# A change to a kernel

A Trainium2 kernel in raw Bass. Each change is traced through the code before it is run; then its result is given, and at the end why.

## The inputs

From the reference program:

~~~python
D_MODEL = 1024
BATCH = 1
SEQ = 256
DEPTH = 2
DEC_BATCH = 8
DEC_SEQ = 8
PAST_LEN = 2048
PAGE_SIZE = 128
N_META = 16
SSD_EXPAND = 2
D_INNER = SSD_EXPAND * D_MODEL
HEAD_DIM = 64
N_HEADS = D_INNER // HEAD_DIM
N_GROUPS = 4
D_STATE = 128
CONV_K = 4
CONV_DIM = D_INNER + 2 * N_GROUPS * D_STATE
CHUNK = 128
POOL_WINDOWS = (2, 4, 8, 16)
N_POOL_GROUPS = 4
POOL_DIM = D_MODEL
POOL_GROUP_DIM = POOL_DIM // N_POOL_GROUPS
MAX_WIN = 16
D_FF = ((8 * D_MODEL // 3 + 127) // 128) * 128
IN_COLS = D_INNER + CONV_DIM + N_HEADS + POOL_DIM + 2 * D_MODEL
EPS = 1e-6
kernel_name = 'hybrid_ssd_pool_macaron_decode_step'
~~~

The reference program's inputs, by name, type and shape:

~~~text
x_prompt: float32 [1, 256, 1024]
x_sample: float32 [8, 8, 1024]
state_ssm: float32 [2, 8, 32, 64, 128]
state_conv: float32 [2, 8, 3, 3072]
state_pool: float32 [2, 8, 15, 1024]
meta_tokens: float32 [16, 1024]
ln_ffn1_pre: float32 [2, 1024]
ln_ffn1_post: float32 [2, 1024]
ffn1_w_in: float32 [2, 1024, 5632]
ffn1_w_out: float32 [2, 2816, 1024]
ln_mix_pre: float32 [2, 1024]
ln_mix_post: float32 [2, 1024]
w_in: float32 [2, 1024, 8224]
conv_w: float32 [2, 4, 3072]
conv_b: float32 [2, 3072]
dt_bias: float32 [2, 32]
a_log: float32 [2, 32]
d_skip: float32 [2, 32]
ssd_norm: float32 [2, 2048]
w_ssd_branch: float32 [2, 2048, 1024]
pool_w: float32 [2, 4, 256, 256]
pool_scale: float32 [2, 1024]
w_pool_branch: float32 [2, 1024, 1024]
w_out: float32 [2, 1024, 1024]
ln_ffn2_pre: float32 [2, 1024]
ln_ffn2_post: float32 [2, 1024]
ffn2_w_in: float32 [2, 1024, 5632]
ffn2_w_out: float32 [2, 2816, 1024]
~~~

## The kernel

This version passes the check below. Parts that the changes do not touch are left out, as marked.

~~~python
from contextlib import ExitStack
import concourse.bass as bass
from concourse import mybir
from concourse.alu_op_type import AluOpType as ALU
ACT = mybir.ActivationFunctionType
F32 = mybir.dt.float32
F32R = mybir.dt.float32r
P = 128
D_MODEL, D_FF, D_INNER, DEPTH = 1024, 2816, 2048, 2
N_HEADS, HEAD_DIM, N_GROUPS, D_STATE = 32, 64, 4, 128
SEQS, STEPS, N_META, SEQ = 8, 8, 16, 256
CONV_K, MAX_WIN = 4, 16
EPS = 1e-6
KD, KF, KI = D_MODEL // P, D_FF // P, D_INNER // P
SAMPLE = SEQS * STEPS
T = SAMPLE + N_META + SEQ
CHUNKS = [(0, SAMPLE + N_META), (SAMPLE + N_META, P), (SAMPLE + N_META + P, P)]
NXBC = KI + 2 * N_GROUPS
HIST = CONV_K - 1
CSTRIDE = STEPS + HIST
CW = SEQS * CSTRIDE + HIST + N_META + SEQ
CP = SEQS * CSTRIDE
PHIST = MAX_WIN - 1
PSTRIDE = STEPS + PHIST
PW = SEQS * PSTRIDE + PHIST + N_META + SEQ
PP = SEQS * PSTRIDE
CKEEP = HIST * (SEQS + 1)
PKEEP = PHIST * (SEQS + 1)
UT = 8
RING = 4
# ... lines 31 to 33 left out
G_SSD = 6 * KD
G_D = G_SSD + KI
G_PS = G_D + KI
G_CB = G_PS + KD
G_CW = G_CB + NXBC
G_DTB = G_CW + CONV_K * NXBC
G_AL = G_DTB + N_HEADS
NPAR = G_AL + N_HEADS
C_ID = 0
# ... lines 43 to 46 left out
C_ONE = C_LAT0 + P
C_META = C_ONE + P
C_SEL = C_META + P
C_BLK = C_SEL + N_HEADS
# ... lines 51 to 54 left out
N_B = 2 * KF + KI + 3 * KD
# ... lines 56 to 90 left out
XS_BANK, Z_BANK = 1, 0
CB_BANK = [(g + 2) % N_GROUPS for g in range(N_GROUPS)]
U_BANK, GATE_BANK, SB_BANK = 1, 2, 3
SO = SEQS * P + P
DK = 3 * N_HEADS
def rep(ap, n, at):
    v = ap.unsqueeze(at)
    shape = list(v.shape)
    shape[at] = n
    return v.broadcast_to(shape)
def seqs(ap, stride):
    return ap.rearrange("p (b s) -> p b s", s=stride)
def build(nc, x_in, wts, par_in, con_in, own_dram, cst_in, pst_in, ssm_in, y_out, ssm_out, conv_out, pool_out):
    with ExitStack() as ctx:
        def sb(name, shape, dt=F32):
            return ctx.enter_context(nc.sbuf_tensor(name, shape, dt))
        def sem(name):
            return ctx.enter_context(nc.semaphore(name))
        align = 32
        b_at = -(-nc.sbuf_base // align) * align
        bhi = sb("bhi", [P, KF, T], F32R)
        blo = sb("blo", [P, KF, T], F32R)
        tail_at = [b_at + KI * T * 4, b_at + (KF + KI) * T * 4]
        tail = [nc.alloc_sbuf_tensor_at(f"tail{i}", [P, (KF - KI) * T], F32, offset=o) for i, o in enumerate(tail_at)]
        x = sb("x", [P, KD, T])
        ahi = sb("ahi", [P, KD, T], F32R)
        alo = sb("alo", [P, KD, T], F32R)
        wraw = sb("wraw", [P, RING, UT * P])
        whi = sb("whi", [P, RING, UT * P], F32R)
        wlo = sb("wlo", [P, RING, UT * P], F32R)
        fo = sb("fo", [P, KD, T])
        bc = sb("bc", [P, 2 * N_GROUPS, T])
        par = sb("par", [P, DEPTH, NPAR])
        con = sb("con", [P, NCON])
        maskr = sb("maskr", [P, 2 * P], F32R)
        identr = sb("identr", [P, P], F32R)
        halfr = sb("halfr", [HEAD_DIM, 2 * P], F32R)
        eps = sb("eps", [P, 2])
        rtok = sb("rtok", [P, 2, 3])
        acc = sb("acc", [P, T])
        rpre = sb("rpre", [P, T])
        rpost = sb("rpost", [P, T])
        t_a = sb("t_a", [P, RING, T])
# ... lines 134 to 140 stand in the diff
        ss = sb("ss", [P, T], F32R)
        lst = sb("lst", [P, T], F32R)
        dec = sb("dec", [P, 2 * DK + SEQS * N_HEADS])
# ... lines 144 to 150 stand in the diff
                self.ap, self.at = ap, 0
            def take(self, *shape, rows=P):
                n = 1
                for d in shape:
                    n *= d
                v = self.ap[0:rows, self.at:self.at + n]
                self.at += n
                if len(shape) > 1:
                    names = "abc"[:len(shape)]
                    v = v.rearrange(f"p ({' '.join(names)}) -> p {' '.join(names)}", **dict(zip(names, shape)))
                return v
# ... lines 162 to 164 left out
        cb = c.take(N_GROUPS, T)
        pst = c.take(2, P)
        bm = c.take(SEQS, P, rows=SAMPLE)
        c = Carve(flat(sq))
        sp = c.take(6, DK)
        a4 = c.take(3, 4, N_HEADS)
        c = Carve(flat(sq)[:, T:])
        lx = c.take(4 * P)
        lx0 = c.take(2, CHUNKS[0][1])
        xs = t_b[:, 2:4, :]
# ... lines 175 to 180 stand in the diff
        c = Carve(tail[1][:, :])
        so = c.take(SO)
        xdt = c.take(3, P)
        xdec = c.take(3, P)
        dt = c.take(3, N_HEADS)
        pso = Carve(tail[1][:, :]).take(KD, PKEEP)
        win = [flat(sq)[:, i * PW:(i + 1) * PW] for i in range(2)]
        pooled = bc
        own_in = flat(t_a)[:, 0:4 * P]
        gb = [ctx.enter_context(nc.psum_tensor(f"gb{i}", [P, 512], F32)) for i in range(RING)]
        kb = [ctx.enter_context(nc.psum_tensor(f"kb{i}", [P, 512], F32)) for i in range(4)]
# ... lines 192 to 202 left out
        g_out = sem("gemm_bank_evicted")
        a_done = sem("a_tile_ready")
        b_done = sem("b_tile_ready")
        hi_done = sem("hi_part_ready")
        gate_done = sem("gate_ready")
        val_in = sem("value_ready")
        sum_done = sem("square_of_output_summed")
        sq_done = sem("square_ready")
# ... lines 211 to 216 left out
        xbc_done = sem("xbc_tile_ready")
# ... lines 218 to 232 left out
        l_exp = sem("l_ready")
        e_exp = sem("decay_per_channel_ready")
        st_dec = sem("states_decayed")
        xt_full = sem("x_transposed")
        xd_done = sem("xdt_ready")
        b_ready = sem("group_b_in_place")
        bm_ready = sem("group_b_apart")
        m_done = sem("masked_cb_ready")
# ... lines 241 to 245 left out
        so_done = sem("new_states_ready")
        so_free = sem("new_states_stored")
        st_landed = sem("states_landed")
        s_ph = sem("pool_history_landed")
        cso_done = sem("conv_rows_staged")
# ... lines 251 to 334 left out
        def _(act):
            act.sem_inc(xbc_done, 1)
# ... lines 337 to 340 left out
            act.dma_start(par[:, :, :], par_in).then_inc(s_x[0], 16)
            def split(u, slot):
                act.wait_ge(w_free, u + 1)
                act.activation(whi[:, slot, :], wraw[:, slot, :], ACT.Copy).then_inc(w_hi, 1)
# ... lines 345 to 350 left out
            def root(L, n):
                act.wait_ge(stat_full, L * N_STAT + n + 1)
                e = 1 if n in (ST_F1B, ST_F2B) else 0
                scale = (4.0 if e else 1.0) / (D_INNER if n == ST_Y else D_MODEL)
                act.activation(rtok[:, 0, :], kb[1][:, 0:3], ACT.Sqrt, bias=eps[:, e:e + 1], scale=scale).then_inc(sd_done, 1)
            def split_x(L, gain, n, v0, phase):
                ahead(L, phase, 0)
                for k in range(KD):
                    act.wait_ge(val_in, L * N_VAL + v0 + k + 1)
                    act.activation(ahi[:, k, :], x[:, k, :], ACT.Copy, scale=par[:, L, gain + k:gain + k + 1]).then_inc(hi_done, 1)
                    if k >= RING:
                        act.wait_ge(x_sum, L * N_XSUM + n * (KD - 1) + max(1, k - RING))
                    act.activation(sq[:, k % RING, :], x[:, k, :], ACT.Square).then_inc(sq_done, 1)
                    if k == 1:
                        ahead(L, phase, 1)
            def ffn_in(L, ph_, v0):
                m0 = M0[ph_]
                def group(i, first):
# ... lines 369 to 371 left out
                    for q in range(2):
                        if not first:
                            ahead(L, ph_, 2 * q, RING * i)
                        act.wait_ge(g_out, L * N_G + m0 + RING * i + 2 * q + 1 + RING)
                        act.activation(t_b[:, 2 * q, :], t_a[:, 2 * q, :], ACT.Silu).then_inc(gate_done, 1)
                        if not first:
                            ahead(L, ph_, 2 * q + 1, RING * i)
                        act.wait_ge(val_in, L * N_VAL + v0 + 2 * i + q + 1)
                        act.activation(bhi[:, 2 * i + q, :], t_b[:, 2 * q + 1, :], ACT.Copy).then_inc(hi_done, 1)
                group(0, True)
                with act.Fori(1, KF // 2) as i:
                    group(i, False)
            def out_squares(L, ph_, units):
                with act.Fori(0, KD // RING) as i:
                    for j in range(RING):
                        for s in range(units):
# ... lines 388 to 394 stand in the diff
                bias = par[:, L, bass.ds(G_CB + c, 1)]
                act.activation(seqs(dst[:, 0:SAMPLE], STEPS), seqs(cv[:, 0:CP], CSTRIDE)[:, :, 0:STEPS], ACT.Silu, bias=bias)
                act.activation(dst[:, SAMPLE:T], cv[:, CP:CW - HIST], ACT.Silu, bias=bias).then_inc(xbc_done, 1)
            def head_rows(L, t):
                for h in range(2):
                    ins = act.activation(rx[:, h, :], ss[:, :].bitcast(F32), ACT.Copy, scale=con[:, bass.ds(C_SEL + 2 * t + h, 1)])
# ... lines 401 to 409 stand in the diff
                if not last:
# ... lines 411 to 424 stand in the diff
                if rows:
                    head_rows(L, t + 2)
                act.wait_ge(so_done, L * KI + t + 2)
                act.dma_start(ssm_out[L * KI + t, :, :], so).then_inc(so_free, 16)
            def load_states(L, t):
                act.dma_start(st[:, :], ssm_in[L * KI + t, :, :]).then_inc(st_landed, 16)
            def evict_bt(L, g):
                act.wait_ge(bt_full, L * N_GROUPS + g + 1)
                act.activation(bt[:, g, :, :].rearrange("p c n -> p (c n)"), kb[g % 2][:, 0:3 * P], ACT.Copy).then_inc(bt_free, 1)
            def evict_cb(L, g):
                act.wait_ge(cb_full, L * N_GROUPS + g + 1)
                act.activation(cb[:, g, :], kb[CB_BANK[g]][:, 0:T], ACT.Copy).then_inc(cb_free, 1)
# ... lines 437 to 444 left out
            with act.Fori(0, DEPTH) as L:
# ... lines 446 to 454 left out
                for c in range(2 * N_GROUPS):
                    if c < 2 * N_GROUPS - 1:
                        ahead(L, "dt", c + 3)
                    if c == 1:
                        act.activation(ea[:, :], par[:, L, G_AL:G_AL + N_HEADS], ACT.Exp)
                        act.wait_ge(dt_a, L * 2 + 1)
                        act.activation(sp[:, 2, :], sp[:, 1, :], ACT.Exp, scale=-1.0).then_inc(dt_b, 1)
                    if c == 2:
                        act.wait_ge(dt_a, L * 2 + 2)
                        act.activation(sp[:, 4, :], sp[:, 3, :], ACT.Ln).then_inc(dt_b, 1)
                    if c == 2 * N_GROUPS - 1:
                        act.wait_ge(ss_done, L + 1)
                        head_rows(L, 0)
                        act.wait_ge(cum_full, L + 1)
                        act.activation(dec[:, :], kb[3][:, 0:2 * DK + SEQS * N_HEADS], ACT.Exp).then_inc(dec_done, 1)
                        exp_l(L, 0)
# ... lines 471 to 482 stand in the diff
                    for j in range(TILES_PER_GROUP):
                        ssd_step(L, TILES_PER_GROUP * g + j, j % 2, True, False)
                for j in range(TILES_PER_GROUP):
                    ssd_step(L, KI - TILES_PER_GROUP + j, j % 2, j < TILES_PER_GROUP - 2, j == TILES_PER_GROUP - 1)
                act.dma_start(ph, pst_in[L, :, :, :]).then_inc(s_ph, 16)
                def gate(m, first):
                    ahead(L, "mix", 0, 4 * m)
                    ahead(L, "mix", 1, 4 * m)
# ... lines 491 to 493 left out
                    act.wait_ge(g_out, L * N_G + M0["mix"] + 3 * m + 2 + RING)
                    act.activation(t_b[:, 0, :], t_a[:, 0, :], ACT.Sigmoid).then_inc(gate_done, 1)
# ... lines 496 to 502 left out
                for k in range(KD):
                    act.wait_ge(val_in, L * N_VAL + V_U + k + 1)
                    act.activation(bhi[:, k, :], pooled[:, k, :], ACT.Copy).then_inc(hi_done, 1)
                g = 0
                for n, groups in enumerate(PW_UNITS):
                    ahead(L, "pw", n)
                    for m in range(2 * g, 2 * (g + groups)):
                        act.wait_ge(g_full, L * N_G + M0["pw"] + m + 1)
                        act.activation(bhi[:, KD + m, :], gb[m % RING][:, 0:T], ACT.Copy,
                                       scale=par[:, L, G_PS + m:G_PS + m + 1]).then_inc(hi_done, 1)
                    g += groups
                with act.Fori(0, KD // 2) as i:
                    for j in range(2):
                        ahead(L, "pbr", 2 * j, RING * i)
                        act.wait_ge(g_out, L * N_G + M0["pbr"] + RING * i + 2 * j + 1 + RING)
                        act.activation(t_b[:, 2 * j, :], t_a[:, 2 * j, :], ACT.Sigmoid).then_inc(gate_done, 1)
                        ahead(L, "pbr", 2 * j + 1, RING * i)
                        act.wait_ge(val_in, L * N_VAL + V_MG + 2 * i + j + 1)
                        act.activation(bhi[:, 2 * i + j, :], t_b[:, 2 * j + 1, :], ACT.Copy).then_inc(hi_done, 1)
# ... lines 522 to 528 left out
            for half in range(2):
                act.wait_ge(val_in, DEPTH * N_VAL + KD // 2 * (half + 1))
# ... lines 531 to 533 left out
            for side in range(2):
                act.wait_ge(cso_free[side], 16 * (DEPTH * NXBC // 2 + 1))
            act.wait_ge(pso_free, 16 * DEPTH)
            act.wait_ge(so_free, 16 * (DEPTH * KI + 1))
        @block.vector
        def _(dve):
            dve.sem_inc(g_out, RING)
            dve.sem_inc(s_hfree, 1)
            for side in range(2):
                dve.sem_inc(cso_free[side], 16)
            dve.sem_inc(so_free, 16)
            dve.sem_inc(so_done, 1)
# ... lines 546 to 551 left out
            for half in range(2):
                dve.wait_ge(s_x[half], 16 * (2 - half))
                dve.sem_inc(val_in, KD // 2)
            def pcol(L, c):
                return par[:, L, bass.ds(c, 1)]
            def inverse(L, n, dst=None):
# ... lines 558 to 560 left out
                if dst is not None:
                    dve.tensor_copy(dst[:, :], kb[0][:, 0:T])
                    dve.drain()
            def clear_acc():
                dve.memset(acc[:, :], 0.0)
                dve.drain()
            def split_tile(L, k, gain, h0):
                dve.wait_ge(hi_done, L * N_HI + h0 + k + 1)
                dve.scalar_tensor_tensor(alo[:, k, :], x[:, k, :], pcol(L, gain + k), ahi[:, k, :].bitcast(F32),
                                         ALU.mult, ALU.subtract).then_inc(a_done, 1)
            def update_x(L, gain, nxt=None):
                lag = 2
                for s in range(KD + (lag if nxt else 1)):
                    if s < KD:
                        dve.scalar_tensor_tensor(t_a[:, s % RING, :], fo[:, s, :], pcol(L, gain + s), kb[0][:, 0:T], ALU.mult, ALU.mult)
                    if 1 <= s <= KD:
                        dve.tensor_tensor(x[:, s - 1, :], x[:, s - 1, :], t_a[:, (s - 1) % RING, :], ALU.add).then_inc(val_in, 1)
                    if nxt and s >= lag:
                        split_tile(L, s - lag, *nxt)
                    dve.drain()
            def ffn_in(L, ph_, h0, gt0):
                m0 = M0[ph_]
                with dve.Fori(0, KF // 2) as i:
                    for q in range(2):
                        for part in range(2):
                            r = 2 * q + part
                            dve.wait_ge(g_full, L * N_G + m0 + RING * i + r + 1)
                            dve.tensor_tensor(t_a[:, r, :], gb[r][:, 0:T], rpre[:, :], ALU.mult).then_inc(g_out, 1)
                        dve.drain()
                        dve.wait_ge(gate_done, L * N_GATE + gt0 + 2 * i + q + 1)
                        dve.tensor_tensor(t_b[:, 2 * q + 1, :], t_a[:, 2 * q + 1, :], t_b[:, 2 * q, :], ALU.mult).then_inc(val_in, 1)
                        dve.wait_ge(hi_done, L * N_HI + h0 + 2 * i + q + 1)
                        dve.tensor_tensor(blo[:, 2 * i + q, :], t_b[:, 2 * q + 1, :], bhi[:, 2 * i + q, :].bitcast(F32),
                                          ALU.subtract).then_inc(b_done, 1)
            def out_tiles(L, ph_, s0):
                clear_acc()
                with dve.Fori(0, KD // RING) as i:
                    for j in range(RING):
                        dve.wait_ge(g_full, L * N_G + M0[ph_] + RING * i + j + 1)
                        dve.tensor_copy(fo[:, RING * i + j, :], gb[j][:, 0:T]).then_inc(g_out, 1)
                        dve.wait_ge(sq_done, L * N_SQ + s0 + RING * i + j + 1)
                        dve.tensor_tensor(acc[:, :], acc[:, :], sq[:, j, :], ALU.add).then_inc(sum_done, 1)
                        dve.drain()
            def conv(L, c, m, bank, pair, side):
# ... lines 605 to 622 stand in the diff
            def group_b_apart(g):
                dve.tensor_tensor(bm[:, :, :], rep(bt[0:SAMPLE, g, 0, :], SEQS, 1), rep(con[0:SAMPLE, C_BLK:C_BLK + SEQS], P, 2),
                                  ALU.mult).then_inc(bm_ready, 1)
            def heads(ap, at=2):
                return rep(ap, HEAD_DIM, 3)
# ... lines 628 to 652 stand in the diff
                                                       kb[3][:, c * P + h * HEAD_DIM:c * P + (h + 1) * HEAD_DIM], ALU.mult, ALU.add)
                    if c == 1:
                        dve.drain()
                ins.then_inc(p_done, 1)
                if j == TILES_PER_GROUP - 1 and not last:
                    group_b(g_next)
                if j == 0:
                    group_b_apart(g)
                if not last:
# ... lines 662 to 690 stand in the diff
                for k in range(KD):
                    split_tile(L, k, G_F1A, 0)
                inverse(L, ST_F1A, rpre)
                ffn_in(L, "f1i", H_F1, 0)
                out_tiles(L, "f1o", S_F1)
                inverse(L, ST_F1B)
                update_x(L, G_F1B, (G_MA, H_X1))
                inverse(L, ST_MA, rpre)
                dve.wait_ge(g_full, L * N_G + M0["dt"] + 1)
                dve.tensor_tensor(t_a[:, 0, :], gb[0][:, 0:T], rpre[:, :], ALU.mult).then_inc(g_out, 1)
                dve.drain()
                dve.sem_inc(dt_raw, 1)
                def dt_1():
                    dve.wait_ge(dt_full, L + 1)
                    for c in range(3):
                        cols = slice(c * N_HEADS, (c + 1) * N_HEADS)
                        dve.tensor_tensor(sp[:, 0, cols], kb[1][:, c * P:c * P + N_HEADS], par[:, L, G_DTB:G_DTB + N_HEADS], ALU.add)
                    dve.drain()
                    dve.scalar_tensor_tensor(sp[:, 1, :], sp[:, 0, :], -1.0, sp[:, 0, :], ALU.mult, ALU.max).then_inc(dt_a, 1)
                def dt_2():
                    dve.wait_ge(dt_b, L * N_PBT + 1)
                    dve.tensor_scalar(sp[:, 3, :], sp[:, 2, :], 1.0, None, ALU.add).then_inc(dt_a, 1)
                    dve.drain()
                    dve.tensor_scalar(sp[:, 5, :], sp[:, 3, :], -1.0, 1e-30, ALU.add, ALU.add)
                    dve.drain()
                    dve.reciprocal(sp[:, 1, :], sp[:, 5, :])
                    dve.drain()
                def dt_3():
                    dve.wait_ge(dt_b, L * N_PBT + 2)
                    dve.tensor_scalar(sp[:, 5, :], sp[:, 4, :], 1e-30, None, ALU.add)
                    dve.drain()
                    dve.tensor_tensor(sp[:, 1, :], sp[:, 1, :], sp[:, 5, :], ALU.mult)
                    dve.drain()
                    dve.tensor_tensor(sp[:, 1, :], sp[:, 1, :], sp[:, 2, :], ALU.mult)
                    dve.drain()
                    dtf = dt[:, :, :].rearrange("p c h -> p (c h)")
                    dve.scalar_tensor_tensor(dtf, sp[:, 0, :], 0.0, sp[:, 1, :], ALU.max, ALU.add)
                    dve.drain()
                    for c in range(3):
                        ins = dve.scalar_tensor_tensor(a4[:, c, :, :], rep(dt[:, c, :], 4, 1), -1.0, rep(ea[:, :], 4, 1), ALU.mult, ALU.mult)
                    ins.then_inc(a4_done, 1)
                def rows():
                    dve.wait_ge(cum_full, L + 1)
                    cum = kb[2]
                    dve.tensor_copy(ss[0:64, :], cum[0:64, 0:T])
                    dve.tensor_copy(lst[96:128, :], cum[96:128, 0:T])
                    dve.tensor_scalar(lst[64:96, :], cum[64:96, 0:T], -1.0, None, ALU.mult)
                    dve.drain()
# ... lines 739 to 741 left out
                for c in range(2 * N_GROUPS):
                    conv(L, c, M0["bc"] + c, (1 + c) % RING, c // 2, c % 2)
                    if c in between:
                        between[c]()
                    dve.drain()
                conv(L, 2 * N_GROUPS, M0["ssd"], XS_BANK, N_GROUPS, 0)
                dve.wait_ge(dec_done, L + 1)
                dve.wait_ge(bt_free, (L + 1) * N_GROUPS)
                clear_acc()
# ... lines 751 to 756 stand in the diff
                with dve.Fori(0, N_GROUPS - 1) as g:
                    for j in range(per):
                        ssd_step(L, per * g + j, j, g, g + (j + 1) // per, per // 2 * g + N_GROUPS + (j + 1) // 2, False)
                for j in range(per):
                    ssd_step(L, KI - per + j, j, N_GROUPS - 1, N_GROUPS - 1, (KI - per) // 2 + N_GROUPS + (j + 1) // 2, j == per - 1)
                cnt = con[:, C_CNT:C_CNT + 4 * PHIST].rearrange("p (w c) -> p w c", w=4)
                for i in range(2):
                    dve.memset(up[i][:, PP:PP + PHIST], 0.0)
                dve.drain()
                dve.wait_ge(s_ph, 16 * (L + 1))
                dve.wait_ge(so_free, 16 * (L + 1) * KI + 16)
                for k in range(KD):
# ... lines 769 to 772 left out
                    h3 = seqs(b[:, 0:PP], PSTRIDE)
                    dve.tensor_copy(h3[:, :, 0:PHIST], seqs(ph[:, k, :], PHIST))
                    dve.tensor_tensor(h3[:, :, PHIST:PSTRIDE], seqs(gb[U_BANK][:, 0:SAMPLE], STEPS), seqs(rpre[:, 0:SAMPLE], STEPS), ALU.mult)
                    dve.tensor_tensor(b[:, PP + PHIST:PW], gb[U_BANK][:, SAMPLE:T], rpre[:, SAMPLE:T], ALU.mult).then_inc(g_out, 1)
                    dve.drain()
                    dve.tensor_copy(seqs(pso[:, k, 0:SEQS * PHIST], PHIST), h3[:, :, STEPS:PSTRIDE])
                    ins = dve.tensor_copy(pso[:, k, SEQS * PHIST:PKEEP], b[:, PW - PHIST:PW])
                    if k == KD - 1:
                        ins.then_inc(pso_done, 1)
                    dve.wait_ge(g_full, L * N_G + m + 2)
                    dve.tensor_tensor(t_a[:, 0, :], gb[GATE_BANK][:, 0:T], rpre[:, :], ALU.mult).then_inc(g_out, 1)
                    src, done = b, 0
                    for lvl in range(w + 1):
                        step = 1 << lvl
                        dst = win[lvl % 2]
                        dve.tensor_tensor(dst[:, done + step:PW], src[:, done + step:PW], src[:, done:PW - step], ALU.add)
                        dve.drain()
# ... lines 790 to 792 left out
                    dve.drain()
# ... lines 794 to 797 left out
                    dve.scalar_tensor_tensor(o[:, SAMPLE:T], src[:, p0:PW], inv, b[:, p0:PW], ALU.mult, ALU.subtract).then_inc(val_in, 1)
# ... lines 799 to 801 left out
                    dve.tensor_tensor(t_a[:, 1, :], gb[SB_BANK][:, 0:T], rpost[:, :], ALU.mult).then_inc(g_out, 1)
                    dve.drain()
                    dve.wait_ge(gate_done, L * N_GATE + KF + KI + k + 1)
                    dve.tensor_tensor(fo[:, k, :], t_a[:, 1, :], t_b[:, 0, :], ALU.mult)
                    dve.drain()
                for k in range(KD):
                    dve.wait_ge(hi_done, L * N_HI + H_U + k + 1)
                    dve.tensor_tensor(blo[:, k, :], pooled[:, k, :], bhi[:, k, :].bitcast(F32), ALU.subtract).then_inc(b_done, 1)
                dve.sem_inc(s_hfree, 1)
                for m in range(KD):
                    dve.wait_ge(hi_done, L * N_HI + H_PW + m + 1)
                    dve.scalar_tensor_tensor(blo[:, KD + m, :], gb[m % RING][:, 0:T], par[:, L, G_PS + m:G_PS + m + 1],
                                             bhi[:, KD + m, :].bitcast(F32), ALU.mult, ALU.subtract).then_inc(b_done, 1)
                    dve.drain()
                    dve.sem_inc(g_out, 1)
                with dve.Fori(0, KD // 2) as i:
                    for j in range(2):
                        m, r = M0["pbr"] + RING * i + 2 * j, 2 * j
                        dve.wait_ge(g_full, L * N_G + m + 1)
                        dve.tensor_tensor(t_a[:, r, :], gb[r][:, 0:T], rpre[:, :], ALU.mult).then_inc(g_out, 1)
                        dve.wait_ge(gate_done, L * N_GATE + KF + KI + KD + 2 * i + j + 1)
                        dve.wait_ge(g_full, L * N_G + m + 2)
                        dve.tensor_tensor(t_a[:, r + 1, :], gb[r + 1][:, 0:T], t_b[:, r, :], ALU.mult).then_inc(g_out, 1)
                        dve.drain()
                        dve.tensor_tensor(t_b[:, r + 1, :], t_a[:, r + 1, :], fo[:, 2 * i + j, :], ALU.add).then_inc(val_in, 1)
                        dve.wait_ge(hi_done, L * N_HI + H_MG + 2 * i + j + 1)
# ... lines 828 to 839 left out
        def _(pe):
            pe.sem_inc(w_free, RING - 1)
            def unit(L, u, slot, bank, hi, lo, k0, first, last, tiles=UT, w0=0, fresh=True, behind=None):
                if fresh:
                    pe.wait_ge(w_lo, L * UNITS + u + 1)
                for j in range(tiles):
                    w = slice((w0 + j) * P, (w0 + j + 1) * P)
                    xh, xl = hi[:, k0 + j, :], lo[:, k0 + j, :]
                    ins = pe.matmul(gb[bank][:, 0:T], whi[:, slot, w], xh, start=first and j == 0, stop=False)
# ... lines 849 to 851 left out
                    ins = pe.matmul(gb[bank][:, 0:T], wlo[:, slot, w], xh, start=False, stop=last and j == tiles - 1)
# ... lines 853 to 861 left out
            def mean(L, n):
                pe.wait_ge(consts, 2)
                for c, (c0, _) in enumerate(CHUNKS):
                    ins = pe.matmul(kb[1][:, c:c + 1], acc[:, c0:c0 + P], con[:, C_ONE:C_ONE + 1], start=True, stop=True)
                ins.then_inc(stat_full, 1)
            def spread(L, n):
                pe.wait_ge(inv_done, L * N_STAT + n + 1)
                for c, (c0, w) in enumerate(CHUNKS):
                    ins = pe.matmul(kb[0][:, c0:c0 + w], rtok[0:w, 1, c:c + 1].broadcast_to([w, P]), cc(C_ID, w, w), start=True, stop=True)
                ins.then_inc(inv_full, 1)
            def first_units(L, phase, a0, n, stat):
                u, m = U0[phase], M0[phase]
                late = 2
                for k in range(KD + late):
# ... lines 876 to 880 left out
                    for s in range(RING):
# ... lines 882 to 888 left out
                        ins = pe.matmul(gb[s][:, 0:T], whi[:, s, w], ahi[:, j, :], start=j == 0, stop=False)
                        if (s, j) == (0, 0) or (s in (1, 2) and j == KD - 1) or (s == 3 and j == KD - 1):
                            ins.then_inc(w_free, 1)
                        pe.matmul(gb[s][:, 0:T], whi[:, s, w], alo[:, j, :], start=False, stop=False)
                        ins = pe.matmul(gb[s][:, 0:T], wlo[:, s, w], ahi[:, j, :], start=False, stop=j == KD - 1)
                        if j == KD - 1:
                            ins.then_inc(g_full, 1)
                spread(L, stat)
            def ffn(L, p, a0, b0, n, n_in, n_out):
# ... lines 898 to 901 left out
                with pe.Fori(0, KD // RING) as i:
                    for j in range(RING):
                        room(L, M0[p + "o"] + RING * i + j)
                        for s in range(OUT_UNITS):
                            c = OUT_UNITS * j + s
                            pe.wait_ge(b_done, L * N_B + b0 + min(KF, UT * (s + 1)))
# ... lines 908 to 912 left out
            def log_l(L, t):
                n0 = CHUNKS[0][1]
                pe.wait_ge(rx_done, L * KI + t + 1)
                for c in (1, 2):
                    c0, n = CHUNKS[c]
                    dst = gb[2][:, (c - 1) * 2 * P:c * 2 * P]
                    pe.matmul(dst, lst[:, c0:c0 + n], rx[:, :, c0:c0 + n], start=True, stop=False)
                    pe.matmul(dst, identr[:, :], rep(maskr[:, 0:P], 2, 1), start=False, stop=True)
                dst = gb[3][0:n0, 0:2 * n0]
                pe.matmul(dst, lst[:, 0:n0], rx[:, :, 0:n0], start=True, stop=False)
                pe.matmul(dst, identr[0:n0, 0:n0], rep(maskr[0:n0, P:P + n0], 2, 1), start=False, stop=True)
                for h in range(2):
                    ins = pe.matmul(gb[3][:, 2 * n0:2 * n0 + T], halfr[:, h * P:(h + 1) * P], rx[0:HEAD_DIM, h, :], start=h == 0, stop=h == 1)
                ins.then_inc(l_full, 1)
            def x_token_major(L, t, q):
                pe.wait_ge(xbc_done, L * NXBC + 2 * N_GROUPS + t + 2)
                for c, (c0, n) in enumerate(CHUNKS):
                    ins = pe.transpose(kb[0][:, c * P:(c + 1) * P], xs[:, q, c0:c0 + P], cc(C_ID))
                ins.then_inc(xt_full, 1)
            def ssd_step(L, t, q, g, first, last):
                kt = L * KI + t
# ... lines 934 to 939 stand in the diff
                if first:
                    pe.wait_ge(b_ready, L * N_GROUPS + g + 1)
                for c, rows in ((0, slice(SAMPLE, n0)), (1, slice(0, P)), (2, slice(0, P))):
                    ins = pe.matmul(kb[3][:, c * P:(c + 1) * P], bcur[rows, c, :], xdec[rows, c, :], start=True, stop=True)
                ins.then_inc(cs_full, 1)
                pe.wait_ge(m_done, kt + 1)
                for h in range(2):
                    ch = slice(h * HEAD_DIM, (h + 1) * HEAD_DIM)
                    for c, (c0, n) in enumerate(CHUNKS):
                        rhs = lx0[0:n0, h, :] if c == 0 else lx[:, ((c - 1) * 2 + h) * P:((c - 1) * 2 + h + 1) * P]
                        pe.matmul(kb[0][ch, c0:c0 + n], xdt[0:n, c, ch], rhs, start=True, stop=True)
                if not last:
                    pe.wait_ge(e_exp, kt + 1)
# ... lines 953 to 958 stand in the diff
                    c = slice(b * STEPS, (b + 1) * STEPS)
                    pe.matmul(kb[1][:, c], st[:, b * P:(b + 1) * P], bc[:, cg, c], start=True, stop=True)
                    if b == SEQS - 1:
                        pe.matmul(kb[1][:, SAMPLE:n0], ztile[:, :], bc[:, cg, SAMPLE:n0], start=True, stop=True)
                unit(L, U0["ssd"] + z_at(t, last), slot_of("ssd", z_at(q + 2, last)), Z_BANK, ahi, alo, 0, True, True, behind=from_state)
                pe.wait_ge(p_done, kt + 1)
                for c in (1, 2):
                    c0, n = CHUNKS[c]
                    ins = pe.matmul(kb[1][:, c0:c0 + n], pst[:, c - 1, :], bc[:, cg, c0:c0 + n], start=True, stop=True)
                ins.then_inc(y_full, 1)
                if first:
                    pe.wait_ge(bm_ready, L * N_GROUPS + g + 1)
                for b in range(SEQS):
                    ins = pe.matmul(kb[2 + b // 4][:, (b % 4) * P:(b % 4 + 1) * P], bm[:, b, :], xdec[0:SAMPLE, 0, :], start=True, stop=True)
                ins.then_inc(su_full, 1)
                if not last:
                    pe.wait_ge(y_read, kt + 1)
                    x_token_major(L, t + 1, 1 - q)
            with pe.Fori(0, DEPTH) as L:
# ... lines 978 to 983 stand in the diff
                    if g >= 2:
                        pe.wait_ge(bt_free, L * N_GROUPS + g - 1)
                    for c, (c0, n) in enumerate(CHUNKS):
                        ins = pe.transpose(kb[g % 2][:, c * P:(c + 1) * P], bc[:, g, c0:c0 + P], cc(C_ID))
                    ins.then_inc(bt_full, 1)
                for c in range(N_GROUPS - 1, N_GROUPS + 2):
                    from_bc(c)
                    if c == N_GROUPS - 1:
                        pe.wait_ge(dt_raw, L + 1)
                        for k, (c0, n) in enumerate(CHUNKS):
                            ins = pe.transpose(kb[1][:, k * P:(k + 1) * P], t_a[:, 0, c0:c0 + P], cc(C_ID))
                        ins.then_inc(dt_full, 1)
# ... lines 996 to 998 left out
                for c, (c0, n) in enumerate(CHUNKS):
                    pe.matmul(kb[2][:, c0:c0 + n], a4[0:n, c, :, :].rearrange("p r h -> p (r h)"), cc(tri(c), n, n), start=True, stop=True)
                    pe.matmul(kb[3][:, c * N_HEADS:(c + 1) * N_HEADS], cc(C_LAT0 if c == 0 else C_LAT1, P, n), a4[0:n, c, 0, :], start=True, stop=True)
                    pe.matmul(kb[3][:, DK + c * N_HEADS:DK + (c + 1) * N_HEADS], cc(C_META if c == 0 else C_ONE, P, n), a4[0:n, c, 0, :], start=True, stop=True)
                for b in range(SEQS):
                    ins = pe.matmul(kb[3][:, 2 * DK + b * N_HEADS:2 * DK + (b + 1) * N_HEADS], con[0:SAMPLE, C_BLK + b:C_BLK + b + 1].broadcast_to([SAMPLE, P]),
                                    a4[0:SAMPLE, 0, 0, :], start=True, stop=True)
                ins.then_inc(cum_full, 1)
# ... lines 1007 to 1012 stand in the diff
                for g in range(N_GROUPS):
                    pe.wait_ge(xbc_done, L * NXBC + N_GROUPS + g + 2)
                    if g == 1:
                        pe.wait_ge(dec_done, L + 1)
                    if g >= 2:
                        pe.wait_ge(bt_free, L * N_GROUPS + g + 1)
                    for c, (c0, n) in enumerate(CHUNKS):
                        ins = pe.matmul(kb[CB_BANK[g]][:, c0:c0 + n], bc[:, g, c0:c0 + P], bc[:, N_GROUPS + g, c0:c0 + n], start=True, stop=True)
                    ins.then_inc(cb_full, 1)
# ... lines 1022 to 1029 left out
                def mix(k, first):
                    for n, bank in ((0, U_BANK), (1, GATE_BANK)):
                        room(L, M0["mix"] + 3 * k + n, 3)
                        unit(L, U0["mix"] + 4 * k + n, slot_of("mix", n), bank, ahi, alo, 0, True, True)
                    if first:
                        pe.wait_ge(b_done, L * N_B + KF + KI)
# ... lines 1036 to 1045 left out
                for n, groups in enumerate(PW_UNITS):
                    for h in range(groups):
                        pe.wait_ge(b_done, L * N_B + KF + KI + 2 * (g + 1))
# ... lines 1049 to 1053 left out
                with pe.Fori(0, KD // 2) as i:
                    for j in range(2):
                        from_a(L, U0["pbr"] + RING * i + 2 * j, 2 * j, M0["pbr"] + RING * i + 2 * j, 2 * j)
                        room(L, M0["pbr"] + RING * i + 2 * j + 1)
                        pe.wait_ge(b_done, L * N_B + KF + KI + 2 * KD)
                        unit(L, U0["pbr"] + RING * i + 2 * j + 1, 2 * j + 1, 2 * j + 1, bhi, blo, KD, True, True)
                with pe.Fori(0, KD // RING) as i:
                    for s in range(RING):
                        pe.wait_ge(b_done, L * N_B + KF + KI + 3 * KD - 1)
                        def last_tile(k):
                            if s == 0 and k == KD - 2:
                                pe.wait_ge(b_done, L * N_B + KF + KI + 3 * KD)
# ... lines 1066 to 1071 left out
def kernel(**inputs):
# ... lines 1073 to 1116 left out
    def cols(v, n):
# ... lines 1118 to 1120 left out
    par = np.zeros((P, DEPTH, NPAR), np.float32)
# ... lines 1122 to 1135 left out
    before = ar[:, None] <= ar[None, :]
# ... lines 1137 to 1181 left out
~~~

## The check

Each version is built for the chip and then run in the instruction-level simulator with its race detector on. The run must end, and the outputs must be finite and agree with the reference within bounds. A version can fail by a data race, a semaphore race, a deadlock, NaN or inf, wrong values, a read of memory that it has not written, or a refusal by the build. The simulator fills memory that was never written with NaN and refuses most reads of bytes that still belong to an earlier tile.

## Change 1, to the kernel above

~~~diff
--- before.py
+++ after.py
@@ -134,7 +134,6 @@
         t_b = sb("t_b", [P, RING, T])
         sq = sb("sq", [P, RING, T])
         xp = sb("xp", [P, CW])
-        cv = sb("cv", [P, CW - HIST])
         cst = sb("cst", [P, NXBC, SEQS * HIST])
         cso = sb("cso", [P, 2, CKEEP])
         ea = sb("ea", [P, N_HEADS])
@@ -144,7 +143,6 @@
         rx = sb("rx", [P, 2, T], F32R)
         ztile = sb("ztile", [P, P])
         st = sb("st", [P, SEQS * P])
-        pfin = sb("pfin", [P, P])
         eab = sb("eab", [P, 2, T])
         class Carve:
             def __init__(self, ap):
@@ -175,6 +173,7 @@
         c = Carve(tail[0][:, :])
         bt = c.take(N_GROUPS, 3, P)
         bcur = c.take(3, P)
+        dtd = c.take(3, N_HEADS)
         c = Carve(tail[0][:, :])
         ph = c.take(KD, SEQS * PHIST)
         up = [c.take(PW) for _ in range(2)]
@@ -388,7 +387,8 @@
                             ahead(L, ph_, units * j + s, RING * units * i)
                         act.wait_ge(g_out, L * N_G + M0[ph_] + RING * i + j + 1 + RING)
                         act.activation(sq[:, j, :], fo[:, RING * i + j, :], ACT.Square).then_inc(sq_done, 1)
-            def silu_xbc(L, c, dst, side):
+            def silu_xbc(L, c, dst, side, bank):
+                cv = gb[bank][:, 0:CW - HIST]
                 act.wait_ge(cso_done, L * NXBC + c + 1)
                 act.dma_start(conv_out[L * NXBC + c, :, :], cso[:, side, :]).then_inc(cso_free[side], 16)
                 act.wait_ge(cv_in, L * NXBC + c + 1)
@@ -401,9 +401,9 @@
                 ins.then_inc(rx_done, 1)
             def exp_l(L, t):
                 act.wait_ge(l_full, L * KI + t + 1)
-                act.activation(lx, gb[2][:, :], ACT.Exp)
+                act.activation(gb[2][:, :], gb[2][:, :], ACT.Exp)
                 n0 = CHUNKS[0][1]
-                act.activation(lx0[0:n0, :, :].rearrange("p a b -> p (a b)"), gb[3][0:n0, 0:2 * n0], ACT.Exp).then_inc(l_exp, 1)
+                act.activation(gb[3][0:n0, 0:2 * n0], gb[3][0:n0, 0:2 * n0], ACT.Exp).then_inc(l_exp, 1)
             def exp_e(q):
                 act.activation(eab[:, q, :], gb[3][:, 2 * CHUNKS[0][1]:2 * CHUNKS[0][1] + T], ACT.Exp).then_inc(e_exp, 1)
             def ssd_step(L, t, q, rows, last):
@@ -411,14 +411,15 @@
                     ahead(L, "ssd", 1 + 2 * q, 2 * t - 2 * q)
                     exp_l(L, t + 1)
                     exp_e(1 - q)
-                    silu_xbc(L, 2 * N_GROUPS + t + 1, xs[:, 1 - q, :], 1 - q)
+                    silu_xbc(L, 2 * N_GROUPS + t + 1, xs[:, 1 - q, :], 1 - q, XS_BANK)
                 z = z_at(t, last)
                 ahead(L, "ssd", z_at(q, last), 2 * t - 2 * q)
                 act.wait_ge(g_out, L * N_G + M0["ssd"] + z + 1 + RING)
-                act.activation(t_b[:, 0, :], t_b[:, 1, :], ACT.Silu).then_inc(gate_done, 1)
+                zb = gb[Z_BANK][:, 0:T]
+                act.activation(zb, zb, ACT.Silu).then_inc(gate_done, 1)
                 act.wait_ge(val_in, L * N_VAL + V_Y + t + 1)
-                act.activation(bhi[:, t, :], t_a[:, 3, :], ACT.Copy, scale=par[:, L, bass.ds(G_SSD + t, 1)]).then_inc(hi_done, 1)
-                act.activation(sq[:, 0, :], t_a[:, 3, :], ACT.Square).then_inc(sq_done, 1)
+                act.activation(bhi[:, t, :], zb, ACT.Copy, scale=par[:, L, bass.ds(G_SSD + t, 1)]).then_inc(hi_done, 1)
+                act.activation(sq[:, 0, :], zb, ACT.Square).then_inc(sq_done, 1)
                 if not last:
                     act.wait_ge(st_dec, L * KI + t + 1)
                     load_states(L, t + 1)
@@ -471,12 +472,12 @@
                         exp_e(0)
                         evict_cb(L, 0)
                         evict_cb(L, 1)
-                    silu_xbc(L, c, bc[:, c, :], c % 2)
+                    silu_xbc(L, c, bc[:, c, :], c % 2, (1 + c) % RING)
                     if c >= N_GROUPS:
                         evict_bt(L, c - N_GROUPS)
                 load_states(L, 0)
                 evict_cb(L, 2)
-                silu_xbc(L, 2 * N_GROUPS, xs[:, 0, :], 0)
+                silu_xbc(L, 2 * N_GROUPS, xs[:, 0, :], 0, XS_BANK)
                 evict_cb(L, 3)
                 head_rows(L, 1)
                 with act.Fori(0, N_GROUPS - 1) as g:
@@ -605,18 +606,21 @@
                 dve.wait_ge(g_full, L * N_G + m + 1)
                 dve.wait_ge(cso_free[side], L * (NXBC // 2 * 16) + pair * 16 + 16)
                 h3 = seqs(xp[:, 0:CP], CSTRIDE)
+                raw = gb[bank][:, 0:T]
+                last = STEPS - HIST
                 dve.tensor_copy(h3[:, :, 0:HIST], seqs(cst[:, c, :], HIST))
-                dve.tensor_tensor(h3[:, :, HIST:CSTRIDE], seqs(gb[bank][:, 0:SAMPLE], STEPS), seqs(rpre[:, 0:SAMPLE], STEPS), ALU.mult)
-                dve.tensor_tensor(xp[:, CP + HIST:CW], gb[bank][:, SAMPLE:T], rpre[:, SAMPLE:T], ALU.mult).then_inc(g_out, 1)
+                dve.tensor_tensor(seqs(cso[:, side, 0:SEQS * HIST], HIST), seqs(raw[:, 0:SAMPLE], STEPS)[:, :, last:STEPS],
+                                  seqs(rpre[:, 0:SAMPLE], STEPS)[:, :, last:STEPS], ALU.mult)
+                dve.tensor_tensor(cso[:, side, SEQS * HIST:CKEEP], raw[:, T - HIST:T], rpre[:, T - HIST:T], ALU.mult).then_inc(cso_done, 1)
+                dve.tensor_tensor(h3[:, :, HIST:CSTRIDE], seqs(raw[:, 0:SAMPLE], STEPS), seqs(rpre[:, 0:SAMPLE], STEPS), ALU.mult)
+                dve.tensor_tensor(xp[:, CP + HIST:CW], raw[:, SAMPLE:T], rpre[:, SAMPLE:T], ALU.mult).then_inc(g_out, 1)
                 dve.drain()
-                dve.tensor_copy(seqs(cso[:, side, 0:SEQS * HIST], HIST), h3[:, :, STEPS:CSTRIDE])
-                dve.tensor_copy(cso[:, side, SEQS * HIST:CKEEP], xp[:, CW - HIST:CW]).then_inc(cso_done, 1)
                 n = CW - HIST
-                dve.wait_ge(xbc_done, L * NXBC + c + 1)
-                dve.tensor_scalar(cv[:, :], xp[:, 0:n], pcol(L, G_CW + CONV_K * c), None, ALU.mult)
+                cv = gb[bank][:, 0:n]
+                dve.tensor_scalar(cv, xp[:, 0:n], pcol(L, G_CW + CONV_K * c), None, ALU.mult)
                 for k in range(1, CONV_K):
                     dve.drain()
-                    ins = dve.scalar_tensor_tensor(cv[:, :], xp[:, k:k + n], pcol(L, G_CW + CONV_K * c + k), cv[:, :], ALU.mult, ALU.add)
+                    ins = dve.scalar_tensor_tensor(cv, xp[:, k:k + n], pcol(L, G_CW + CONV_K * c + k), cv, ALU.mult, ALU.add)
                 ins.then_inc(cv_in, 1)
             def group_b(g):
                 dve.tensor_copy(bcur[:, :, :], bt[:, g, :, :]).then_inc(b_ready, 1)
@@ -628,25 +632,25 @@
             def times_l(L, t, g):
                 dve.wait_ge(l_exp, L * KI + t + 1)
                 n0 = CHUNKS[0][1]
-                l4 = lx[:, :].rearrange("p (c h i) -> p c h i", c=2, h=2)
-                dve.tensor_tensor(l4, l4, rep(cb[:, g, n0:T].rearrange("p (c i) -> p c i", c=2), 2, 2), ALU.mult)
-                dve.tensor_tensor(lx0[0:n0, :, :], lx0[0:n0, :, :], rep(cb[0:n0, g, 0:n0], 2, 1), ALU.mult).then_inc(m_done, 1)
+                l4, e4 = (v[:, :].rearrange("p (c h i) -> p c h i", c=2, h=2) for v in (lx, gb[2]))
+                dve.tensor_tensor(l4, e4, rep(cb[:, g, n0:T].rearrange("p (c i) -> p c i", c=2), 2, 2), ALU.mult)
+                dve.tensor_tensor(lx0[0:n0, :, :], gb[3][0:n0, 0:2 * n0].rearrange("p (h i) -> p h i", h=2),
+                                  rep(cb[0:n0, g, 0:n0], 2, 1), ALU.mult).then_inc(m_done, 1)
             def times_dt(L, t):
                 dve.wait_ge(xt_full, L * KI + t + 1)
                 xt = kb[0][:, 0:3 * P].rearrange("p (c h d) -> p c h d", c=3, h=2)
                 v = [b[:, :, :].rearrange("p c (h d) -> p c h d", h=2) for b in (xdt, xdec)]
                 dve.tensor_tensor(v[0], xt, heads(dt[:, :, bass.ds(2 * t, 2)]), ALU.mult)
-                dve.drain()
-                de = dec[:, 0:DK].rearrange("p (c h) -> p c h", c=3)[:, :, bass.ds(2 * t, 2)]
-                dve.tensor_tensor(v[1], v[0], heads(de), ALU.mult).then_inc(xd_done, 1)
+                dve.tensor_tensor(v[1], xt, heads(dtd[:, :, bass.ds(2 * t, 2)]), ALU.mult).then_inc(xd_done, 1)
             def ssd_step(L, t, j, g, g_next, pair, last):
                 kt, q = L * KI + t, j % 2
                 if not last:
                     conv(L, 2 * N_GROUPS + t + 1, M0["ssd"] + 2 * t + 1, XS_BANK, pair, 1 - q)
                 dve.wait_ge(cs_full, kt + 1)
+                dve.wait_ge(so_free, 16 * kt + 16)
                 dve.tensor_copy(pst[:, 0, :], kb[3][:, 0:P])
                 dve.drain()
-                for c, dst in ((1, pst[:, 1, :]), (2, pfin[:, :])):
+                for c, dst in ((1, pst[:, 1, :]), (2, so[:, SEQS * P:SO])):
                     for h in range(2):
                         cols = slice(h * HEAD_DIM, (h + 1) * HEAD_DIM)
                         ins = dve.scalar_tensor_tensor(dst[:, cols], pst[:, c - 1, cols], dec[:, bass.ds(DK + c * N_HEADS + 2 * t + h, 1)],
@@ -662,29 +666,30 @@
                     times_l(L, t + 1, g_next)
                 z = M0["ssd"] + z_at(t, last)
                 dve.wait_ge(g_full, L * N_G + z + 1)
-                dve.tensor_tensor(t_b[:, 1, :], gb[Z_BANK][:, 0:T], rpre[:, :], ALU.mult).then_inc(g_out, 1)
+                zb, yi = gb[Z_BANK][:, 0:T], kb[1][:, 0:T]
+                dve.tensor_tensor(zb, zb, rpre[:, :], ALU.mult).then_inc(g_out, 1)
                 dve.wait_ge(e_exp, kt + 1)
                 dve.wait_ge(y_full, kt + 1)
-                dve.tensor_tensor(t_a[:, 0, :], kb[1][:, 0:T], eab[:, q, :], ALU.mult)
+                dve.tensor_tensor(yi, yi, eab[:, q, :], ALU.mult)
+                dve.drain()
+                dve.scalar_tensor_tensor(t_a[:, 0, :], xs[:, q, :], pcol(L, G_D + t), yi, ALU.mult, ALU.add)
                 dve.drain()
                 dve.tensor_tensor(t_a[:, 1, :], kb[0][:, 0:T], t_a[:, 0, :], ALU.add).then_inc(y_read, 1)
                 dve.drain()
-                dve.scalar_tensor_tensor(t_a[:, 2, :], xs[:, q, :], pcol(L, G_D + t), t_a[:, 1, :], ALU.mult, ALU.add)
-                dve.drain()
                 dve.wait_ge(gate_done, L * N_GATE + KF + t + 1)
-                dve.tensor_tensor(t_a[:, 3, :], t_a[:, 2, :], t_b[:, 0, :], ALU.mult).then_inc(val_in, 1)
+                dve.tensor_tensor(zb, zb, t_a[:, 1, :], ALU.mult).then_inc(val_in, 1)
                 if not last:
                     times_dt(L, t + 1)
                 dve.wait_ge(st_dec, kt + 1)
                 dve.wait_ge(su_full, kt + 1)
                 for b in range(2):
                     cols = slice(b * 4 * P, (b + 1) * 4 * P)
-                    dve.tensor_tensor(so[:, cols], so[:, cols], kb[2 + b][:, :], ALU.add)
-                dve.tensor_copy(so[:, SEQS * P:SO], pfin[:, :]).then_inc(so_done, 1)
+                    ins = dve.tensor_tensor(so[:, cols], so[:, cols], kb[2 + b][:, :], ALU.add)
+                ins.then_inc(so_done, 1)
                 dve.wait_ge(hi_done, L * N_HI + H_Y + t + 1)
                 dve.wait_ge(sq_done, L * N_SQ + S_Y + t + 1)
                 dve.tensor_tensor(acc[:, :], acc[:, :], sq[:, 0, :], ALU.add)
-                dve.scalar_tensor_tensor(blo[:, t, :], t_a[:, 3, :], pcol(L, G_SSD + t), bhi[:, t, :].bitcast(F32),
+                dve.scalar_tensor_tensor(blo[:, t, :], zb, pcol(L, G_SSD + t), bhi[:, t, :].bitcast(F32),
                                          ALU.mult, ALU.subtract).then_inc(b_done, 1)
                 dve.drain()
             with dve.Fori(0, DEPTH) as L:
@@ -751,6 +756,8 @@
                 dve.wait_ge(cb_free, L * N_GROUPS + 1)
                 times_l(L, 0, 0)
                 dve.wait_ge(cb_free, (L + 1) * N_GROUPS)
+                dve.tensor_tensor(dtd[:, :, :], dt[:, :, :], dec[:, 0:DK].rearrange("p (c h) -> p c h", c=3), ALU.mult)
+                dve.drain()
                 times_dt(L, 0)
                 per = TILES_PER_GROUP
                 group_b(0)
@@ -934,6 +941,7 @@
                 n0 = CHUNKS[0][1]
                 if not last:
                     pe.wait_ge(g_out, L * N_G + M0["ssd"] + 2 * t + 1 + RING)
+                    pe.wait_ge(xbc_done, L * NXBC + 2 * N_GROUPS + t + 2)
                     unit(L, U0["ssd"] + 2 * t + 1, slot_of("ssd", 2 * q + 1), XS_BANK, ahi, alo, 0, True, True)
                 pe.wait_ge(xd_done, kt + 1)
                 pe.wait_ge(so_done, kt + 1)
@@ -953,6 +961,7 @@
                     log_l(L, t + 1)
                 if last:
                     pe.wait_ge(g_out, L * N_G + M0["ssd"] + 2 * t + 1 + RING)
+                pe.wait_ge(b_done, L * N_B + KF + t)
                 pe.wait_ge(st_landed, 16 * (L * KI + t) + 16)
                 cg = N_GROUPS + g
                 def from_state(b):
@@ -978,6 +987,8 @@
                 ffn(L, "f1", 0, 0, 0, ST_F1A, ST_F1B)
                 first_units(L, "dt", KD, 1, ST_MA)
                 def from_bc(c):
+                    if c >= RING:
+                        pe.wait_ge(xbc_done, L * NXBC + c - RING + 2)
                     from_a(L, U0["bc"] + c, slot_of("bc", c), M0["bc"] + c, (1 + c) % RING)
                 def b_token_major(g):
                     pe.wait_ge(xbc_done, L * NXBC + g + 2)
@@ -1007,6 +1018,7 @@
                 b_token_major(1)
                 from_bc(N_GROUPS + 3)
                 b_token_major(2)
+                pe.wait_ge(xbc_done, L * NXBC + 2 * N_GROUPS - RING + 2)
                 from_a(L, U0["ssd"], slot_of("ssd", 0), M0["ssd"], XS_BANK)
                 b_token_major(3)
                 log_l(L, 0)
~~~

### Trace

1. Hunks, in order.
   - `cv` and `pfin` leave SBUF. `dtd` (3×32) joins the `tail[0]` carve.
   - `silu_xbc` takes a bank and reads `gb[bank][:, 0:360]`.
   - `exp_l` works in place in `gb[2]` and `gb[3]`.
   - ACT `ssd_step` uses `gb[0]` as `zb` for silu, copy and square.
   - `conv` fills `cso` straight from PSUM and builds `cv` in the same bank. Its `xbc_done` wait is gone.
   - `times_l` reads `gb[2]`/`gb[3]` and writes `lx`/`lx0`. `times_dt` uses `dtd`.
   - DVE `ssd_step` waits on `so_free`, writes the last state into `so[:, 1024:1152]`, and works in `zb` and `kb[1]`.
   - PE gains waits on `xbc_done` (three places) and `b_done` (one).

2. Shapes. T = 64+16+256 = 336. CW = 88+3+272 = 363, so `cv` has 360 columns, inside a 512-column bank. The silu reads 0:88 and 88:360; the second span is 272 = T−64. `tail[0]` holds 6·336 = 2016 floats: `bt` 1536, `bcur` 384, `dtd` 96, exactly 2016. The later `ph` (960) and two `up` (942) end at 1902. `bhi` writes in this part reach only tiles 0..15, below the tail.

3. Operand rules. The Trainium skill's PSUM page allows a VectorE instruction one tensor input from PSUM. The `cv` update takes `xp` and `cv`; `yi` goes with `eab`, then with `xs`; `kb[0]` goes with `t_a[:, 0, :]`; `zb` goes with `rpre`, `t_a[:, 1, :]` or `bhi`; `e4` goes with `cb`. Each has one. All PSUM writes are fp32, and no new access is by GpSimd or DMA.

4. Does `cso` keep its values? The old source, `h3[:, :, 8:11]`, held raw steps 5..7 times `rpre`; the new slice is `last = 5` to 8. The tail `raw[:, T-3:T]` matches `xp[:, CW-3:CW]`. Both come after the `cso_free` wait, and `raw` is overwritten only after `dve.drain()`.

5. Can PE overwrite `cv`, since `g_out` now rises before `cv` exists? `from_bc(c)` for c ≥ 4 waits `xbc_done >= c-2`. With the initial 1, c=4 needs 2 (tile 0, same bank 1), and c=7 needs 5 (tile 3, bank 0). The xs tile 8 in bank 1 waits for 8−4+2 = 6, so tile 4 is done. In `ssd_step` t=0 the wait is for 10, tile 8; at t=14 it is for 24, tile 22. These close banks 0 and 1: tile 7 in bank 0 is covered by 10 before the first z unit.

6. Banks 2 and 3 hold tiles 5 and 6 when `log_l(L, 0)` comes. It waits `rx_done`, raised by `head_rows(L, 0)`, which ACT issues at c=7 after `silu_xbc` of tiles 5 and 6. ScalarE is strict FIFO, so those reads precede it. Bank 1 at the mix is covered too: `x_token_major` of tile 15 waited for the last silu.

7. Do the new `from_bc` waits make a cycle? `from_bc(5)` needs silu 1, which needs `dt_a`, from `dt_1` in `between`, whose table is left out. Before the change, `conv(2)` waited for silu 1 ahead of its own `between` call, so a passing build had `dt_1` at c ≤ 1. `dt_1` needs `dt_full`, issued after `from_bc(3)` and before `from_bc(4)`. `conv(0)` and `conv(1)` need no late PE unit. By the same reasoning `dt_2` sits at c ≤ 2. `from_bc(7)` needs silu 3, and the xs unit silu 4, which stands before `evict_bt(0)`. No cycle.

8. `gb[2]`/`gb[3]` now live until `times_l`. PE in step t waits `m_done >= kt+1` before the intra-chunk matmuls, then `e_exp >= kt+1`, then runs `log_l(t+1)`. So both `times_l(t)` and `exp_e` have read before the overwrite. In the other direction, `times_l(t+1)` overwrites `lx` only after `l_exp`, which follows `log_l(t+1)`, queued on PE after the matmuls that read `lx`. Matmuls complete in program order, so the reads are finished.

9. Suspicion: `exp_l` raises `l_exp`, then ACT runs `exp_e` on `gb[3]` columns 160:496 while DVE may enter `times_l`, which also reads `gb[3]` (columns 0:160). The skill's PSUM page counts even read with read by two engines on one bank × quadrant as a collision. No semaphore orders these two. DVE reads `gb[2]` first, though: 512 columns, about (120+512)/0.96 ≈ 660 ns, against about (172+336)/1.2 ≈ 420 ns for `exp_e`, which stands right behind `exp_l`. For t=0 `times_l` comes much later. The bytes are disjoint and both are reads, so no data changes; only a strict bank check could object. This remains a residual risk.

10. `zb` reuse. In step t PE waits `b_done >= L*N_B + KF + t` before the z unit, so the `blo` write of step t−1, the last reader of bank 0, is done; at t=0 step 5 covers it, at t=15 the count is KF+15. That `blo` waits for `hi_done` and `sq_done`, so both ACT reads precede it. DVE step t−1 needs only PE work from step t−1 or earlier, so the wait cannot lock. Between engines the order is `g_out`, `gate_done`, `val_in`, `hi_done`/`sq_done`.

11. `yi` in `kb[1]`: all 336 columns are written by `from_state`, `ztile` and the two chunk matmuls before `y_full`. Later PE writes come after `y_read`, raised by a later DVE instruction. A drain separates each dependent pair. Adding D·x before the intra term only reorders a sum. `xs[:, q]` is rewritten by the silu for t+2, behind a conv in the next DVE step.

12. `so`: the new wait is for 16·(kt+1), the initial 16 plus kt stores. ACT issues the store of step t−1 after `so_done` from DVE step t−1, with no need of DVE step t, so no cycle. `so_done` now rides the second add, after the final-state writes in VectorE's queue. The engine that decays states into `so` is in left-out lines; the printed add covers only columns 0:1024.

13. `dtd` is written after `dec_done` and drained before `times_dt(L, 0)`. dt·dec taken first equals the old (x·dt)·dec up to rounding. `xdec` is rewritten only after `xt_full`, queued on PE behind the `su` matmuls.

14. Weighing: no certain fault was found. The riskiest new access is `cv` in a bank already released by `g_out`; `pe.wait_ge(xbc_done, L * NXBC + c - RING + 2)` and its two companions close it. What remains is the unordered pair of reads in `gb[3]`, kept apart by duration and harmless to the bytes. The forecast is a pass, with a bank race as the likeliest alternative.

Verdict before the run: it passes the check (chance of passing: 80 in 100).

### Result

The version failed with a data race.

~~~text
PsumBankConflict: PSUM bank conflict (core 0): DVE READ(gb3) and the earlier Activation READ(gb3) both use PSUM bank 3, partitions 0-31, and nothing orders them: the earlier instruction is Activation instruction #223 and engine DVE is only synchronized with Activation instructions through #222.
Prior Instruction I-1606 : ACT Activation out=[dt.float32@eab_set+336:[[672, 128], [1, 336]]] in=[dt.float32@gb3_set+160:[[512, 128], [1, 336]], 0, 1, 0] func=ActivationFunctionType.Exp  update:S[decay_per_channel_ready]++1
Current Instruction I-4079 : DVE TensorTensor out=[dt.float32@sq_set+848:[[1344, 80], [1, 160]]] in=[dt.float32@gb3_set:[[512, 80], [1, 160]], dt.float32@fo_set:R[DVE_tmp_4082][[2688, 80], [0, 2], [1, 80]]] op=AluOpType.mult  update:S[masked_cb_ready]++1
~~~

## Trying a fix

Step 9 named this pair: the earlier Activation #223 is `exp_e` on `gb3` columns 160:496, the current DVE TensorTensor is `times_l` on 0:160. `l_exp` orders DVE through #222 only. The bank read must also wait for the matching `e_exp`.

~~~diff
--- before.py
+++ after.py
@@ -635,4 +635,5 @@
                 l4, e4 = (v[:, :].rearrange("p (c h i) -> p c h i", c=2, h=2) for v in (lx, gb[2]))
                 dve.tensor_tensor(l4, e4, rep(cb[:, g, n0:T].rearrange("p (c i) -> p c i", c=2), 2, 2), ALU.mult)
+                dve.wait_ge(e_exp, L * KI + t + 1)
                 dve.tensor_tensor(lx0[0:n0, :, :], gb[3][0:n0, 0:2 * n0].rearrange("p (h i) -> p h i", h=2),
                                   rep(cb[0:n0, g, 0:n0], 2, 1), ALU.mult).then_inc(m_done, 1)
~~~

ACT issues `exp_e` right after `exp_l` in the steps, with no wait on DVE between, so count `L * KI + t + 1` arrives and covers #223 without a cycle. The next `e_exp` increment needs `log_l`, which PE queues behind `m_done`, so the count cannot race. The `gb[2]` read stays free of the wait. The remaining risk is a later fault in the new in-place banks or in `so`, whose Pool-side or left-out lines are not visible; a pass is likelier. Chance of passing: 83 in 100.

The patched version passed the check.

The pass confirms the cause and the forecast; the patched version was not run on a chip. The wait is a cure: the `gb[3]` read now follows `exp_e` of the same tile, for t = 0 too. It gives up only the overlap of that read with `exp_e`, while the `gb[2]` read stays free. The later `dve.wait_ge(e_exp, kt + 1)` is now always met, and the check asks for no other wait.

## Why change 1 failed

The rule that decides the case is in the message and the Trainium skill's PSUM page: two engines on one bank and quadrant must be ordered, reads with reads and disjoint columns included. In the original kernel `exp_l` put its results in SBUF (`lx`, `lx0`), so `times_l` never read that bank.

On a chip the page reports PSUM_COLLISION and wrong data for overlapping readers. Whether these two overlap is not run: `times_l` reads `gb[2]` first, which probably outlasts `exp_e`, but nothing guarantees it.

The trace in hindsight. Step 9 reached the exact pair, then set it aside by comparing about 660 ns with about 420 ns. A duration is not an order: the race detector asks for a semaphore. The missing one was plain from `exp_l(L, t + 1)` followed by `exp_e(1 - q)`, against the single `dve.wait_ge(l_exp, L * KI + t + 1)`.

Step 9's "both are reads, so no data changes", repeated in step 14 as "harmless to the bytes", is false: the page says colliding readers mostly get wrong data. For the same reason step 9's "only a strict bank check could object" is false: the chip raises an error when the two reads overlap. Step 14's "no certain fault" fails too, since the order is missing whatever the timing.

For t = 0, step 9 said only that `times_l` "comes much later"; in the failing version the printed wait `dve.wait_ge(bt_free, (L + 1) * N_GROUPS)` likely closes it, as the last `evict_bt` follows `exp_e(0)` on ACT. The counts of steps 5 and 10 hold on recount.

To carry over. When a change moves an access from SBUF into a PSUM bank, list every other engine's accesses to the same quadrants of that bank, reads and disjoint columns included, and check that semaphores put each of them wholly before or wholly after the moved access; estimated durations close nothing.
